# A change to a kernel

A Trainium2 kernel in raw Bass. Each change is traced through the code before it is run; then its result is given, and at the end why.

## The inputs

From the reference program:

~~~python
D_MODEL = 1024
BATCH = 1
SEQ = 256
DEPTH = 1
GRID_W = 64
CTX_LEN = 256
N_MIXERS = 2
MIXER_GDN = 0
MIXER_POOL = 1
N_DIRS = 2
GDN_HEADS = 8
GDN_HEAD_DIM = 128
GDN_KEY_DIM = GDN_HEADS * GDN_HEAD_DIM
GDN_VALUE_DIM = GDN_HEADS * GDN_HEAD_DIM
GDN_QKV_DIM = 2 * GDN_KEY_DIM + GDN_VALUE_DIM
GDN_AB_DIM = N_DIRS * 2 * GDN_HEADS
GDN_PROJ_DIM = GDN_QKV_DIM + GDN_VALUE_DIM + GDN_AB_DIM
CONV_W = 5
CHUNK = 64
POOL_WINDOWS = (2, 4, 8, 16)
POOL_GROUPS = len(POOL_WINDOWS)
POOL_GROUP_DIM = D_MODEL // POOL_GROUPS
N_EXPERTS = 16
EC_CAPACITY_FACTOR = 2
D_EXPERT = 2048
N_MOD = 6
RMS_EPS = 1e-6
DEPTH_2 = 2
Q_BLOCK = 128
D_RNN = 1024
N_RNN_BLOCKS = 8
RNN_BLOCK = D_RNN // N_RNN_BLOCKS
CONV_WIDTH = 4
LRU_C = 8.0
N_HEADS = 16
HEAD_DIM = 64
D_ATTN = N_HEADS * HEAD_DIM
D_FF = 2816
EPS = 1e-6
N_BRANCH = 2
OFF_LRU_X = 0
OFF_LRU_G = OFF_LRU_X + D_RNN
OFF_Q = OFF_LRU_G + D_RNN
OFF_K = OFF_Q + D_ATTN
OFF_V = OFF_K + D_ATTN
OFF_F = OFF_V + D_ATTN
def setup_inputs(seed=0):
    out = dict(first_inputs(seed))
    for name, value in second_inputs(seed + 1).items():
        if name != "x":
            out[name + "_2"] = value
    return out
def setup_inputs(seed=0):
    import zlib
    import numpy as np
    out = dict(_drawn_inputs(seed))
    spreads = {}
    factors = {'ctx': 4.091,
     'c_ctx': 8.0,
     'b_mod': 2.801,
     'norm_mix_g': 8.0,
     'norm_ffn_g': 8.0,
     'gdn_o_gain': 8.0,
     'g_ffn1_2': 4.462,
     'g_mix_2': 4.825,
     'b_gate_2': 8.0,
     'conv_b_2': 2.822,
     'b_a_2': 26.841,
     'b_x_2': 8.0,
     'g_q_2': 8.0,
     'g_k_2': 8.0,
     'g_ffn2_2': 5.088}
    for name, (base, spread) in spreads.items():
        noise = np.random.default_rng([zlib.crc32(name.encode()), seed]).standard_normal(out[name].shape)
        drawn = base * np.exp(spread * noise) if base else spread * noise
        out[name] = __import__('jax').numpy.asarray(drawn.astype(out[name].dtype))
    for name, factor in factors.items():
        out[name] = (out[name] * factor).astype(out[name].dtype)
    return out
~~~

## The kernel

This version passes the check below. Parts that the changes do not touch are left out, as marked.

~~~python
import math
from contextlib import ExitStack
import concourse.bass as bass
from concourse import mybir
ALU = mybir.AluOpType
ACT = mybir.ActivationFunctionType
F32 = mybir.dt.float32
AX_X = mybir.AxisListType.X
P = 128
D = 1024
KC = D // P
T = 256
# ... lines 13 to 19 left out
NRE = 10
# ... lines 21 to 23 left out
LAYERS = 2
FF = 2816
FC = FF // P
# ... lines 27 to 29 left out
C_ID = 0
# ... lines 31 to 42 left out
class Signals:
    def __init__(self, nc, ctx, stage, per_turn):
        self.per = per_turn
        self.sem = {n: ctx.enter_context(nc.semaphore(f"{stage}_{n}")) for n in per_turn}
        self.made = {n: 0 for n in per_turn}
    def next(self, name):
        self.made[name] += 1
        return self.sem[name]
    def value(self, turn, name, count):
        return turn * self.per[name] + count
    def close(self, turns=1):
        bad = {n: (m, self.per[n] * turns) for n, m in self.made.items() if m != self.per[n] * turns}
        assert not bad, bad
class Turns:
    def __init__(self, nc, ctx, stage, per_turn):
        self.per = per_turn
        self.sem = {n: ctx.enter_context(nc.semaphore(f"{stage}_{n}")) for n in per_turn}
        self.made = {n: 0 for n in per_turn}
    def next(self, name):
        self.made[name] += 1
        return self.sem[name]
    def at(self, turn, name, count=None):
        return self.per[name] * turn + (self.per[name] if count is None else count)
    def close(self, turns):
        bad = {n: (m, self.per[n] * turns) for n, m in self.made.items() if m != self.per[n] * turns}
        assert not bad, bad
def first_block_mixer(nc, env, ctx, tiles):
    a = env.inputs
    def sb(name, shape):
        return tiles.enter_context(nc.sbuf_tensor(name, shape, F32))
# ... lines 73 to 75 left out
    ring = env.ring
# ... lines 77 to 118 left out
    S, W, vs, vn = (space[:, 2048 + 512 * n:2560 + 512 * n].rearrange("p (x c) -> p x c", x=4) for n in range(4))
# ... lines 120 to 165 left out
    env.mix = pr
    env.oT = oT
    env.s_wo = s_wo
    env.s_h1 = s_h1
    env.s_hp = s_hp
    env.mixer_sems = [*rt.sem.values(), *hd.sem.values(), *pr.sem.values(), s_vec, s_x, s_ab, s_mod, *s_w, *s_wo, s_fsw, s_fsr, s_inw, s_xl, s_yl, s_h1, s_hp]
# ... lines 172 to 185 left out
    def sync(sp):
# ... lines 187 to 216 left out
        def mod_slab(h):
# ... lines 218 to 220 left out
            sp.dma_start(ring[:, 4, :].rearrange("p (k n) -> p k n", k=KC), w_mod[:, :, n * 512:(n + 1) * 512]).then_inc(s_mod, 16)
# ... lines 222 to 257 left out
        sp.dma_start(ring[:, NR - 1, :].rearrange("p (k n) -> p k n", k=KC), w_out[:, :, 0:512]).then_inc(s_wo[0], 16)
        sp.wait_ge(hd.sem["mod_ps"], HEADS)
        sp.dma_start(ring[:, 4, :].rearrange("p (k n) -> p k n", k=KC), w_out[:, :, 512:1024]).then_inc(s_wo[1], 16)
# ... lines 261 to 272 left out
    def tensor(pe):
# ... lines 274 to 300 left out
        for n in range(EARLY_MOD):
            pe.wait_ge(env.full[n], 16)
# ... lines 303 to 307 left out
            i.then_inc(env.slab_free, 1)
# ... lines 309 to 588 left out
    def scalar(act):
# ... lines 590 to 602 left out
        act.wait_ge(env.slab_free, EARLY_MOD)
# ... lines 604 to 740 left out
    def vector(dve):
# ... lines 742 to 750 left out
        nc.vector.tensor_scalar(stat[:, 2, :], stat[:, 0, :], 1.0 / D, EPS, ALU.mult, ALU.add).then_inc(pre.next("mean"), 1)
# ... lines 752 to 847 left out
        def pair(p):
# ... lines 849 to 860 left out
            for c in range(4):
                if c > 0:
                    for x, (hh, d) in enumerate(CHAINS):
                        t = tile_of(d, c)
                        gotp("kS_ps", p, 4 * (c - 1) + x + 1)
                        nc.vector.scalar_tensor_tensor(W[:, x, :], ps[4 + x][:, 0:P], col[:, par, hh, 1, 4 * d + t:4 * d + t + 1], bv[:, par, hh, d, t, :], ALU.mult, ALU.subtract).then_inc(pr.next("W"), 1)
                if c == 3:
                    continue
                for x, (hh, d) in enumerate(CHAINS):
# ... lines 870 to 872 left out
                        nc.vector.tensor_copy(S[:, x, :], ps[4 + x][:, 0:P]).then_inc(pr.next("S"), 1)
                    else:
                        nc.vector.scalar_tensor_tensor(S[:, x, :], S[:, x, :], gtexp[:, 2 * p + hh, d, t:t + 1], ps[4 + x][:, 0:P], ALU.mult, ALU.subtract).then_inc(pr.next("S"), 1)
# ... lines 876 to 881 left out
            for hh in range(2):
# ... lines 883 to 885 left out
                nc.vector.tensor_tensor(oh, oh, ps[(3, 1)[hh]][:, 0:T], ALU.subtract).then_inc(pr.next("o"), 1)
# ... lines 887 to 897 left out
        def added(m):
            return nc.vector.scalar_tensor_tensor(hT[:, m, :], ps[4 + m // 2][:, (m % 2) * T:(m % 2 + 1) * T], modT[:, 0, 16 + m:17 + m], hT[:, m, :], ALU.mult, ALU.add)
# ... lines 900 to 922 left out
        for d in range(2):
            nc.vector.tensor_tensor(gv[:, :, d, 0, :], ab[:, :, d, 0, :], dtb[:, d * 8:d * 8 + 8].unsqueeze(1).to_broadcast((P, 4, 8)), ALU.add)
# ... lines 925 to 928 left out
        nc.vector.scalar_tensor_tensor(gl[:], gy[:], 0.0, gl[:], ALU.max, ALU.add).then_inc(pre.next("softp"), 1)
# ... lines 930 to 942 left out
        nc.vector.tensor_tensor(gtail[:], gtot[:], gcum[:], ALU.subtract).then_inc(pre.next("gtail"), 1)
# ... lines 944 to 948 left out
        for p in range(PAIRS):
# ... lines 950 to 954 left out
            elif p == PAIRS - 2:
# ... lines 956 to 958 left out
                nc.vector.scalar_tensor_tensor(env.mcoef[:], modT[:, 0, 32:40], 1.0, vec[:, 72:80], ALU.add, ALU.mult).then_inc(rt.next("mcoef"), 1)
# ... lines 960 to 965 left out
    def gpsimd(pool):
        nc.gpsimd.memset(cact[:], 0.0).then_inc(pre.next("zeroed"), 1)
        pool.wait_ge(env.slab_free, 2)
        nc.gpsimd.memset(env.wrp, 0.0).then_inc(rt.next("wrp_zero"), 1)
        nc.gpsimd.memset(Y, 0.0)
        nc.gpsimd.memset(X, 0.0).then_inc(pre.next("zeroed"), 1)
        pool.wait_ge(env.slab_free, EARLY_MOD)
        for p in range(PAIRS):
            if p:
                pool.wait_ge(s_inw, 32 * p)
            flat = R.rearrange("p i j -> p (i j)")
            nc.gpsimd.memset(flat, 0.0).then_inc(pr.next("r_zero"), 1)
            pool.wait_ge(s_fsr, 32 * (p + 1))
            pool.wait_ge(pr.sem["r_zero"], pr.at(p, "r_zero"))
            nc.gpsimd.tensor_copy(F[32:64], RT[32:64].rearrange("p i j -> p j i")).then_inc(pr.next("f_low"), 1)
            pool.wait_ge(pr.sem["f_low"], pr.at(p, "f_low", 1))
            nc.gpsimd.memset(flat[:, 0:1024:33], 1.0).then_inc(pr.next("fs"), 1)
            for j in range(31):
                m, n = 31 - j, j + 1
                pool.wait_ge(pr.sem["fs"], pr.at(p, "fs", 2 * j + 1))
                t = outer[:, 0:m * n].rearrange("p (m n) -> p m n", m=m)
                nc.gpsimd.tensor_tensor(t, F[:, j + 1:, j:j + 1].to_broadcast((64, m, n)), R[:, j:j + 1, 0:n].to_broadcast((64, m, n)), ALU.mult).then_inc(pr.next("fs"), 1)
                pool.wait_ge(pr.sem["fs"], pr.at(p, "fs", 2 * j + 2))
                i = nc.gpsimd.tensor_tensor(R[:, j + 1:, 0:n], R[:, j + 1:, 0:n], t, ALU.subtract)
                if j < 30:
                    i.then_inc(pr.next("fs"), 1)
                else:
                    i.then_inc(pr.next("f_low"), 1)
            pool.wait_ge(pr.sem["f_low"], pr.at(p, "f_low"))
            nc.gpsimd.tensor_copy(RT, R.rearrange("p i j -> p j i")).then_inc(pr.next("inverses"), 1)
    def close():
        pre.close(1)
        rt.close(1)
        hd.close(HEADS)
        pr.close(PAIRS)
    return (sync, tensor, scalar, vector, gpsimd), close
GATE_UP_DOWN = (("g", 0), ("u", 0), ("g", 1), ("u", 1), ("g", 2), ("u", 2), ("g", 3), ("u", 3),
                ("d", 0), ("d", 1), ("d", 2), ("d", 3))
EXPERT_SLABS = len(GATE_UP_DOWN)
# ... lines 1005 to 1010 left out
def moe_prefetch(nc, env, sp, first, end):
    for i in range(first, end):
        env.load(sp, i, expert_slab(env, 0, i))
def first_block_moe(nc, env, ctx, tiles):
    a = env.inputs
    def sb(name, shape):
        return tiles.enter_context(nc.sbuf_tensor(name, shape, F32))
    const, ring, ps, hT, modT, vec = env.const, env.ring, env.ps, env.hT, env.modT, env.vec
# ... lines 1019 to 1021 left out
    GC = D // G
# ... lines 1023 to 1032 left out
    lgT = sb("logits_grouped", [P, T])
# ... lines 1034 to 1043 left out
    hid = beats[:, 0:512]
    hidT = beats[:, 512:1024].rearrange("p (c s) -> p c s", c=4)
    ys = beats[:, 1024:1024 + GC]
    pre = Signals(nc, ctx, "moe_pre", {n: 0 for n in (
        "h1", "late_ps", "utok_ps", "lgT", "lg_ps", "m_sq", "m_root", "m_self", "m_max", "m_exp", "m_aff", "utok_out",
        "rank_rows_ps", "ranks", "beat_ps", "zeroed", "picked", "xs_ps", "xs_out", "xs_out_a", "m_h2", "rows_zero")})
# ... lines 1050 to 1052 left out
    env.m_h2 = pre.sem["m_h2"]
    env.lvecs = ex.sem["lvecs"]
# ... lines 1055 to 1057 left out
    def slot_of(s):
        return ring[:, s, :] if s < NR else more[:, s - NR, :]
# ... lines 1060 to 1063 left out
    def layer_rows():
        found = []
        for l in range(LAYERS):
# ... lines 1067 to 1080 left out
    def sync(sp):
        rows = layer_rows()
        for e in range(EXPERTS):
            for i in range(NR if e == 0 else 0, EXPERT_SLABS):
                n = e * EXPERT_SLABS + i
                if n >= NRE:
                    sp.wait_ge(env.slab_free, freed(0, n - NRE + 1))
                src = expert_slab(env, e, i)
                sp.dma_start(slot_of(n % NRE).rearrange("p (k n) -> p k n", k=src.shape[1]), src).then_inc(env.full[n % NRE], 16)
# ... lines 1090 to 1098 left out
    def tensor(pe):
# ... lines 1100 to 1109 left out
        for m in range(KC):
            w = ring[:, NR - 1 if m < 4 else 4, :].rearrange("p (k n) -> p k n", k=KC)
# ... lines 1112 to 1161 left out
        first = pick[:, :, 0:4, :].rearrange("p t e s -> p t (e s)")
        for k in range(KC):
            i = chosen(first_bank(k), k, first)
# ... lines 1165 to 1169 left out
        for m in range(4):
            nc.tensor.matmul(ps[4 + m][:, 0:2], hid[:, 0:P], hid[:, 0:2], start=True, stop=False, skip_group_check=True)
        def column_groups(i, kk, out, x, cols, first, last):
            for c in range(G):
                ins = nc.tensor.matmul(out[32 * c:32 * c + 32, 0:cols], x, slot_of((q * EXPERT_SLABS + i) % NRE).rearrange("p (k n) -> p k n", k=2 if cols == 512 else 4)[:, kk, c * cols:(c + 1) * cols],
                                       start=first, stop=last, skip_group_check=True)
            return ins
        for q in range(EXPERTS):
            x = xg[:, q // 4 % 2, :, q % 4 * CAP:(q % 4 + 1) * CAP]
            if q % 4 in (1, 2) and q + 4 < EXPERTS:
                half = q % 4 - 1
                pe.wait_ge(ex.sem["pickg"], q // 4 + 1)
                for k in range(4 * half, 4 * half + 4):
                    ins = chosen(ps[2][:, (k % 4) * P:(k % 4 + 1) * P], k, pickg)
                ins.then_inc(ex.next("xg_ps"), 1)
            if q == EXPERTS - 1:
                pe.wait_ge(s_rows, 16 * 28)
                for l in range(LAYERS):
                    ins = nc.tensor.transpose(ps[2][:, l * P:l * P + NVL], env.rows[0:NVL, l, :], const[0:NVL, C_ID, 0:NVL])
                ins.then_inc(ex.next("lvecs_ps"), 1)
            for i, (kind, j) in enumerate(GATE_UP_DOWN):
                n = q * EXPERT_SLABS + i
                pe.wait_ge(env.full[n % NRE], 16 * ((n % NRE < EARLY_MOD) + n // NRE + 1))
                if kind == "d":
                    if j == 0:
                        pe.wait_ge(ex.sem["gsel"], q + 1)
                        for t in range(NT):
                            ins = nc.tensor.transpose(ps[3][:, 256 + t * P:256 + (t + 1) * P], gsel[:, t].rearrange("p g s -> p (g s)"), ident)
                        ins.then_inc(ex.next("gpT_ps"), 1)
# ... lines 1199 to 1203 left out
                        for c in range(4):
                            ins = nc.tensor.transpose(ps[2][:, c * P:(c + 1) * P], hid[:, c:512:4], ident)
                        ins.then_inc(ex.next("hidT_ps"), 1)
                        pe.wait_ge(ex.sem["hidT"], q + 1)
                    for kk in range(4):
                        ins = column_groups(i, kk, ps[3], hidT[:, kk, 32 * j:32 * j + 32], GC, j == 0 and kk == 0, j == 3 and kk == 3)
                else:
                    for kk in range(2):
                        ins = column_groups(i, kk, ps[0 if kind == "g" else 1], x[:, 2 * j + kk, :], 512, j == 0 and kk == 0, j == 3 and kk == 1)
                ins.then_inc(env.slab_free, 1)
            pe.wait_ge(ex.sem["gpT"], q + 1)
            pe.wait_ge(ex.sem["y_out"], q + 1)
            for half in range(2):
                for g in range(G):
                    ins = nc.tensor.matmul(ps[4 + g][:, half * T:(half + 1) * T], ys[32 * g:32 * g + 32, half * P:(half + 1) * P], gpT[32 * g:32 * g + 32, :],
                                           start=False, stop=False, skip_group_check=True)
            ins.then_inc(ex.next("comb_ps"), 1)
    def scalar(act):
# ... lines 1222 to 1247 left out
        for q in range(EXPERTS):
            act.wait_ge(env.slab_free, freed(q, slabs_through("g", 3) - EARLY_MOD))
# ... lines 1250 to 1254 left out
    def vector(dve):
        def link(ins):
            ins.then_inc(pre.next("m_self"), 1)
            dve.wait_ge(pre.sem["m_self"], pre.made["m_self"])
        dve.wait_ge(env.s_hp, KC)
        for m in range(KC):
            dve.wait_ge(env.s_h1, KC + m + 1)
            nc.vector.scalar_tensor_tensor(hT[:, m, :], late_bank(m), modT[:, 0, 16 + m:17 + m], hT[:, m, :], ALU.mult, ALU.add).then_inc(pre.next("h1"), 1)
        dve.wait_ge(pre.sem["lg_ps"], 1)
        dve.wait_ge(pre.sem["m_sq"], 4)
        link(nc.vector.tensor_tensor(rn[:, 0, :], ssq[:, 0, :], ssq[:, 1, :], ALU.add))
# ... lines 1266 to 1268 left out
        for t in range(NT):
            i = nc.vector.scalar_tensor_tensor(lg[:, t, :], lg[:, t, :], rn[:, 2, t:t + 1], env.cvec[:], ALU.mult, ALU.add)
# ... lines 1271 to 1291 left out
        link(nc.vector.tensor_tensor(cnt[:, 1].rearrange("p t (e q) -> p t e q", q=4), cnt[:, 0].rearrange("p t (e q) -> p t e q", q=4), ps[5][:, T:2 * T].rearrange("p (t q e) -> p t e q", t=NT, q=4)[:, :, 0:4, :], ALU.subtract))
# ... lines 1293 to 1295 left out
        for n in (0, 2):
            dve.wait_ge(pre.sem["xs_ps"], n + 1)
            for k in (2 * n, 2 * n + 1):
                i = nc.vector.tensor_scalar(xg[:, 0, k, :], first_bank(k), gain[:, 0, k // 2, k % 2:k % 2 + 1], gain[:, 1, k // 2, k % 2:k % 2 + 1], ALU.mult, ALU.add)
# ... lines 1300 to 1306 left out
        for q in range(EXPERTS):
# ... lines 1308 to 1312 left out
            elif q % 4 in (1, 2) and q + 4 < EXPERTS:
                dve.wait_ge(ex.sem["xg_ps"], q // 4 * 2 + q % 4)
                for k in range(4 * (q % 4 - 1), 4 * (q % 4)):
                    i = nc.vector.tensor_scalar(xg[:, (q // 4 + 1) % 2, k, :], ps[2][:, (k % 4) * P:(k % 4 + 1) * P], gain[:, 0, k // 2, k % 2:k % 2 + 1], gain[:, 1, k // 2, k % 2:k % 2 + 1], ALU.mult, ALU.add)
                i.then_inc(ex.next("xg"), 1)
            if q == EXPERTS - 1:
                dve.wait_ge(ex.sem["lvecs_ps"], 1)
                nc.vector.tensor_copy(env.vall[:], ps[2][:, 0:LAYERS * P].rearrange("p (l n) -> p l n", l=LAYERS)[:, :, 0:NVL]).then_inc(ex.next("lvecs"), 1)
            dve.wait_ge(ex.sem["silu_gate_done"], q + 1)
            dve.wait_ge(env.slab_free, freed(q, slabs_through("u", 3) - EARLY_MOD))
            nc.vector.tensor_tensor(hid, ps[1][:, :], sg, ALU.mult).then_inc(ex.next("hidden"), 1)
# ... lines 1324 to 1326 left out
            dve.wait_ge(env.slab_free, freed(q, slabs_through("d", 3) - EARLY_MOD))
# ... lines 1328 to 1330 left out
        nc.vector.tensor_scalar(env.gain0[:, 0, :], env.gain0[:, 0, :], EPS, None, ALU.add)
# ... lines 1332 to 1334 left out
        def weighted(m):
            nc.vector.scalar_tensor_tensor(hT[:, m, :], ps[4 + m // 2][:, (m % 2) * T:(m % 2 + 1) * T], modT[:, 0, 40 + m:41 + m], hT[:, m, :], ALU.mult, ALU.add).then_inc(pre.next("m_h2"), 1)
        env.weighted = weighted
    def gpsimd(pool):
        nc.gpsimd.memset(env.rows[:], 0.0).then_inc(pre.next("rows_zero"), 1)
        pool.wait_ge(pre.sem["beat_ps"], EXPERTS)
        nc.gpsimd.memset(hid[:, 0:P], 0.0).then_inc(pre.next("zeroed"), 1)
    def close():
        ex.close()
    return (sync, tensor, scalar, vector, gpsimd), close
# ... lines 1345 to 1369 left out
V_FFN, V_MIX, V_BG, V_CW, V_CB, V_BA, V_BX, V_LAM, V_GQ, V_GK, V_BF, NVL = (0, 96), 8, 16, 32, 64, 72, 80, 88, 104, 105, 106, 107
# ... lines 1371 to 1378 left out
def layer_slot(i):
    return (FIRST_SLOT + i) % NR
def layer_prefetch(nc, env, sp):
    for i in range(NR):
        sp.wait_ge(env.slab_free, EARLY_MOD + EXPERTS * EXPERT_SLABS - NRE + i + 1 if i < NR - FIRST_SLOT else SLABS_BEFORE - NR + i + 1)
        env.load(sp, layer_slot(i), layer_slab(env, 0, i))
def second_block(nc, env, out, ctx):
    def sb(name, shape):
        return ctx.enter_context(nc.sbuf_tensor(name, shape, F32))
    const, ring, ps, hT, vec = env.const, env.ring, env.ps, env.hT, env.vec
# ... lines 1389 to 1393 left out
    hid = sb("ffn_hidden", [P, FC, T])
    gates = hid[:, 0:16, :]
    Sx = hid[:, 16:22, :].rearrange("p a b -> p (a b)").rearrange("p (b h c) -> p b h c", b=2, h=2)
# ... lines 1397 to 1401 left out
    ig = sb("lru_i", [P, KC, T])
# ... lines 1403 to 1410 left out
    pT = (sb("probsT", [P, 384])[:], env.router[:])
    fg = sb("forget", [64 + AH, 3, T])
    cumt = sb("cum_tokens", [P, NT, AH])
    mx = sb("attn_stats", [P, 2, 3, NT, 2])
    xrow = r[:].rearrange("p k t -> p (k t)")
    s_out = env.s_out
# ... lines 1417 to 1423 stand in the diff
        "lam": 1, "ix": 4, "lru_act": 4, "lru": 4,
        "s_ps": 8, "s_masked": 8, "s_max": 8, "s_exp": 8, "p_norm": 8, "pT_ps": 16, "pT": 16, "o_ps": 8, "o_out": 8,
        "yl_ps": 2, "ml": 4, "ya_ps": 2, "m": 4, "wo_ps": 2})
    wsum = [[buf[:, 4 * half:4 * half + 4, :] for buf in pair for half in range(2)] for pair in
            ((qn, kn), (vtok[:].rearrange("p t (k n) -> p (t k) n", n=T), ig))]
    xsum = [xr[:].rearrange("p k (h t) -> p (k h) t", h=2)[:, 4 * i:4 * i + 4, :] for i in range(4)]
    kept = [[gl[:, 4 * par + i, :].rearrange("p (j t) -> p j t", j=2) for i in range(3)] for par in range(2)]
    UP = 2 * FF // 512
# ... lines 1432 to 1434 left out
    def quarter(s, i, t):
        c = 4 * s + 2 * i
        return c < FC, hid[:, c % FC:c % FC + 2, t * P:(t + 1) * P]
    def up_at(n, s, event):
        return 61 * n + 1 + 6 * (s - 1) + event
    def joined_at(n, s, event):
        return 30 * n + 3 * (s - 1) + event
# ... lines 1442 to 1450 stand in the diff
        return 22 * n + (2 if s == 5 else 2 + 4 * (s - 5))
    def full_at(layer, i):
        s = layer_slot(i)
        return layer * (16 * LAYER_SLABS // NR) + 16 * (len(range(s, EXPERTS * EXPERT_SLABS, NRE)) + (s < EARLY_MOD) + i // NR + 1)
    def sync(sp):
        base = SLABS_BEFORE - NR + 1
        for l in range(LAYERS):
            for i in range(NR if l == 0 else 0, LAYER_SLABS):
                sp.wait_ge(env.slab_free, l * LAYER_SLABS + base + i)
                env.load(sp, layer_slot(i), layer_slab(env, l, i))
# ... lines 1461 to 1465 left out
    def tensor(pe):
        for l in range(LAYERS):
            slab = [0]
            def take():
                i = slab[0]
                pe.wait_ge(env.full[layer_slot(i)], full_at(l, i))
                return ring[:, layer_slot(i), :]
            def used(ins):
                ins.then_inc(env.slab_free, 1)
                slab[0] += 1
            def first_slab(n, name):
                w = take()
                if n == 2:
                    pe.wait_ge(ly.sem["res"], ly.value(l, "res", 6))
                for k in range(KC):
                    if k == (4 if l == 0 and n == 0 else 3):
                        if l == 0 and n == 0:
                            pe.wait_ge(env.m_h2, KC)
# ... lines 1484 to 1513 left out
            def ffn(n):
                first_slab((0, 2)[n], "up_ps")
                for s in range(1, UP):
                    w = take().rearrange("p (k n) -> p k n", k=KC)
                    S1, S2, S3, S4 = wsum[s % 2]
# ... lines 1519 to 1528 left out
                    elif s > 2:
                        pe.wait_ge(ly.sem["joined"], ly.value(l, "joined", joined_at(n, s - 2, J_12)))
                        if quarter(s - 2, 1, 0)[0]:
                            pe.wait_ge(ly.sem["gate_act"], ly.value(l, "gate_act", gate_at(n, s - 2)))
                        else:
                            pe.wait_ge(ly.sem["hid"], ly.value(l, "hid", hid_at(n, s - 2)))
# ... lines 1535 to 1546 stand in the diff
                    product(Y, S4, uT[:, 4:8, P:]).then_inc(ly.next("up_ps"), 1)
                    pe.wait_ge(ly.sem["joined"], ly.value(l, "joined", joined_at(n, s, J_22)))
                    used(product(X, w[:, 4:8, 256:512], T4))
                pe.wait_ge(ly.sem["hid"], ly.value(l, "hid", hid_at(n, UP - 2)))
                k0 = 0
                while k0 < FC:
                    nk = LAYER_PLAN[slab[0]][3]
                    w = take()
                    pe.wait_ge(ly.sem["hid"], ly.value(l, "hid", hid_at(n, 5 + ((k0 + nk - 1) // 2 + 1) // 2)))
                    ends = k0 + nk == FC
                    for k, m in ([(k, m) for m in range(KC) for k in range(k0, FC)] if ends else [(k, m) for k in range(k0, k0 + nk) for m in range(KC)]):
                        i = nc.tensor.matmul(ps[4 + m // 2][:, (m % 2) * T:(m % 2 + 1) * T], w[:, (k - k0) * D + m * P:(k - k0) * D + (m + 1) * P], hid[:, k, :],
# ... lines 1559 to 1710 left out
        for half in range(2):
            for k in range(4 * half, 4 * half + 4):
                if k % 2 == 0:
                    pe.wait_ge(ly.sem["res"], ly.value(LAYERS - 1, "res", 8 + k // 2 + 1))
# ... lines 1715 to 1717 left out
    S_UP = (0, 11 + 8 + 17 + 6)
    S_DOWN_END = (11 + 8 - 1, LAYER_SLABS - 1)
    S_QK, S_F, S_V, S_LX, S_LG0, S_WA, S_WX, S_LG1, S_G, S_LO, S_AO, S_WO = 19, 23, 24, 26, 28, 29, 30, 31, 32, 36, 38, 40
    def bank_of_run(l, name, b, first_slab, before=0):
        if b % 2 == 0:
            return ly.sem[name], ly.value(l, name, before + b // 2 + 1)
        return env.slab_free, l * LAYER_SLABS + SLABS_BEFORE + first_slab + b // 2 + 1
    def through(l, i):
        return l * LAYER_SLABS + SLABS_BEFORE + i + 1
    def two(ap):
        return ap.rearrange("p (k t) -> p k t", k=2)
    def scalar(act):
        act.wait_ge(env.lvecs, 1)
        for l in range(LAYERS):
            vl = vall[:, l, :]
            def first_norm():
                for k in range(KC):
                    act.wait_ge(env.m_h2, k + 1)
# ... lines 1736 to 1746 left out
            def norm(n):
                for c in range(4):
                    act.wait_ge(ly.sem["res"], ly.value(l, "res", 4 * (n - 1) + c + 1))
# ... lines 1750 to 1752 left out
            def ffn(n):
                for b in range(2):
                    act.wait_ge(ly.sem["gate_sc"], ly.value(l, "gate_sc", 2 * n + b + 1))
                    nc.scalar.activation(hid[:, 2 * b:2 * b + 2, :], hid[:, 2 * b:2 * b + 2, :], ACT.Silu).then_inc(ly.next("gate_act"), 1)
                for s in range(1, UP):
                    X, Y = (two(ps[3 * (s % 2) + i][:, 0:T]) for i in range(2))
                    def copied(event, dst, src):
                        act.wait_ge(ly.sem["up_ps"], ly.value(l, "up_ps", up_at(n, s, event)))
                        nc.scalar.activation(dst, src, ACT.Copy).then_inc(ly.next("up_copy"), 1)
                    def gate_joined(i, t, event):
                        gate, dst = quarter(s, i, t)
                        if gate:
                            act.wait_ge(ly.sem["joined"], ly.value(l, "joined", joined_at(n, s, event)))
                            nc.scalar.activation(dst, dst, ACT.Silu).then_inc(ly.next("gate_act"), 1)
# ... lines 1767 to 1774 left out
                    if gate:
                        act.wait_ge(env.slab_free, through(l, S_UP[n] + s))
                        nc.scalar.activation(dst, X, ACT.Silu).then_inc(ly.next("gate_act"), 1)
# ... lines 1778 to 1830 left out
            def lg_out(b):
                act.wait_ge(ly.sem["lg_ps"], ly.value(l, "lg_ps", b // 2 + 1)) if b % 2 == 0 else act.wait_ge(env.slab_free, through(l, (S_LG0, S_LG1)[b // 2]))
                nc.scalar.activation(gl[:, 2 * b:2 * b + 2, :], two(ps[b][:, :]), ACT.Gelu_apprx_tanh).then_inc(ly.next("lgelu"), 1)
            def rx_out(which):
                dst, bias, name, dn, s = ((r, V_BA, "ra_ps", "r", S_WA), (ig, V_BX, "ix_ps", "i", S_WX))[which]
                for b in range(4):
                    act.wait_ge(ly.sem[name], ly.value(l, name, b + 1)) if b < 3 else act.wait_ge(env.slab_free, through(l, s))
# ... lines 1838 to 1906 left out
    def vector(dve):
        for l in range(LAYERS):
            vl = vall[:, l, :]
            def link(ins):
                ins.then_inc(ly.next("l_self"), 1)
                dve.wait_ge(ly.sem["l_self"], ly.made["l_self"])
            def first_gained(k):
                dve.wait_ge(env.m_h2, k + 1)
                nc.vector.tensor_scalar(ug[:, k, :], hT[:, k, :], env.gain0[:, 1, k:k + 1], None, ALU.mult).then_inc(ly.next("ug"), 1)
            def gained(n, c):
                gain = (None, vl[:, V_MIX:V_MIX + KC], vl[:, V_FFN[1]:V_FFN[1] + KC], vall[:, (l + 1) % LAYERS, V_FFN[0]:V_FFN[0] + KC])[n]
                dve.wait_ge(ly.sem["res"], ly.value(l, "res", 4 * (n - 1) + c + 1))
# ... lines 1919 to 1929 left out
            def norm(n):
                if l or n:
                    for half in range(2):
                        dve.wait_ge(ly.sem["nsq"], ly.value(l, "nsq", 4 * n + 2 * half + 2))
                        i = nc.vector.tensor_tensor(sqn[:, 4 * half:4 * half + 2, :], sqn[:, 4 * half:4 * half + 2, :], sqn[:, 4 * half + 2:4 * half + 4, :], ALU.add)
                    i.then_inc(ly.next("nred"), 1)
                    dve.wait_ge(ly.sem["nred"], ly.value(l, "nred", 2 * n + 1))
                    nc.vector.tensor_tensor(sqn[:, 0:2, :], sqn[:, 0:2, :], sqn[:, 4:6, :], ALU.add).then_inc(ly.next("nred"), 1)
                dve.wait_ge(ly.sem["nroot"], ly.value(l, "nroot", n + 1))
                link(nc.vector.reciprocal(rnb[:, 0:T], rnb[:, 0:T]))
                for k in range(KC):
                    nc.vector.tensor_tensor(uT[:, k, :], ug[:, k, :], rnb[:, 0:T], ALU.mult).then_inc(ly.next("xn"), 1)
# ... lines 1942 to 1974 stand in the diff
                    nc.vector.tensor_tensor(hid[:, 2 * b:2 * b + 2, :], two(ps[b][:, :]), rn2, ALU.mult).then_inc(ly.next("gate_sc"), 1)
                for s in range(1, UP):
                    X, Y, Z = (two(ps[3 * (s % 2) + i][:, 0:T]) for i in range(3))
                    p1, u2, p5 = kept[s % 2]
                    def joined(i, t, event, produced, copied, src, own):
                        gate, dst = quarter(s, i, t)
                        dve.wait_ge(ly.sem["up_ps"], ly.value(l, "up_ps", up_at(n, s, produced)))
                        dve.wait_ge(ly.sem["up_copy"], ly.value(l, "up_copy", copied_at(n, s, copied)))
                        nc.vector.tensor_tensor(dst if gate else own, src, own, ALU.add).then_inc(ly.next("joined"), 1)
                        if not gate:
# ... lines 1985 to 1995 stand in the diff
                    if not gate:
                        dve.wait_ge(env.slab_free, through(l, S_UP[n] + s))
                        nc.vector.tensor_tensor(dst, X, dst, ALU.mult).then_inc(ly.next("hid"), 1)
                    if n == 0 and s == 1:
# ... lines 2000 to 2008 stand in the diff
                    ins.then_inc(ly.next("res"), 1)
                    if c >= 1 and (n == 0 or l < LAYERS - 1):
                        gained((1, 3)[n], c - 1)
                if n == 0 or l < LAYERS - 1:
                    gained((1, 3)[n], 3)
# ... lines 2014 to 2018 left out
            def lam_end():
                dve.wait_ge(ly.sem["lru_act"], ly.value(l, "lru_act", 1))
                link(nc.vector.tensor_scalar(lam[:, 1, :], lam[:, 2, :], 2.0, None, ALU.add))
# ... lines 2022 to 2024 left out
                link(nc.vector.tensor_scalar(lam[:, 3, :], lam[:, 2, :], 2.0 / 17, 2.0 / 15, ALU.mult, ALU.add))
                for odd in (13, 11, 9, 7, 5, 3, 1):
                    link(nc.vector.tensor_tensor(lam[:, 3, :], lam[:, 3, :], lam[:, 2, :], ALU.mult))
                    link(nc.vector.tensor_scalar(lam[:, 3, :], lam[:, 3, :], 2.0 / odd, None, ALU.add))
                link(nc.vector.tensor_tensor(lam[:, 3, :], lam[:, 3, :], lam[:, 1, :], ALU.mult))
                link(nc.vector.scalar_tensor_tensor(lam[:, 2, :], lam[:, 0, :], 0.0, lam[:, 3, :], ALU.max, ALU.add))
# ... lines 2031 to 2038 stand in the diff
                        first_gained(k - 1)
                first_gained(KC - 1)
            lam_begin()
            norm(0)
            ffn(0)
# ... lines 2044 to 2053 left out
            dve.wait_ge(env.slab_free, through(l, S_F))
            nc.vector.tensor_scalar(fg[0:AH, 0, :], ps[6][0:AH, 0:T], vl[0:AH, V_BF:V_BF + 1], None, ALU.add).then_inc(ly.next("f_in"), 1)
            dve.wait_ge(ly.sem["f_act"], ly.value(l, "f_act", 3))
            link(nc.vector.scalar_tensor_tensor(fg[0:AH, 0, :], fg[0:AH, 0, :], 0.0, fg[0:AH, 1, :], ALU.min, ALU.subtract))
            link(nc.vector.tensor_tensor_scan(fg[0:AH, 1, :], const[0:AH, C_ONES2:C_ONES2 + 2, :].rearrange("p a b -> p (a b)"), fg[0:AH, 0, :], 0.0, ALU.mult, ALU.add))
# ... lines 2059 to 2061 left out
            def taps(b):
                dve.wait_ge(ly.sem["xr0"], ly.value(l, "xr0", b + 1))
                for j in range(3):
                    o = 3 - j
                    for m in range(2):
                        n = 2 * b + m
                        i = nc.vector.scalar_tensor_tensor(xr[:, n, o:T], ps[b][:, m * T:(m + 1) * T - o], vl[:, V_CW + 8 * j + n:V_CW + 8 * j + n + 1], xr[:, n, o:T], ALU.mult, ALU.add)
# ... lines 2069 to 2072 left out
            def masked(p):
# ... lines 2074 to 2077 left out
                for hh in range(2):
                    h = 2 * p + hh
                    nc.vector.scalar_tensor_tensor(sx[:, hh, 0:P], ps[4 + hh][:, 0:P], cumt[:, 0, h:h + 1], const[:, C_CAUSAL + 1, :], ALU.add, ALU.add)
                    i = nc.vector.scalar_tensor_tensor(sx[:, hh, P:384], ps[4 + hh][:, P:384], cumt[:, 1, h:h + 1], const[:, C_CAUSAL:C_CAUSAL + 2, :].rearrange("p a b -> p (a b)"), ALU.add, ALU.add)
# ... lines 2082 to 2092 left out
            def lru(c):
# ... lines 2094 to 2097 left out
                link(nc.vector.scalar_tensor_tensor(r[:, sl, :], la[:, sl, :], 1.0, r[:, sl, :], ALU.add, ALU.mult))
                link(nc.vector.tensor_tensor(ig[:, sl, :], ig[:, sl, :], r[:, sl, :], ALU.mult))
                for n in (2 * c, 2 * c + 1):
                    i = nc.vector.tensor_tensor_scan(r[:, n, :], la[:, n, :], ig[:, n, :], 0.0, ALU.mult, ALU.add)
# ... lines 2102 to 2116 left out
            for c in range(4):
                dve.wait_ge(ly.sem["i"], ly.value(l, "i", c + 1))
                if c == 3:
                    dve.wait_ge(env.slab_free, through(l, S_WX))
# ... lines 2121 to 2132 left out
            normed(7)
            lru(3)
            for b in range(4):
                dve.wait_ge(*bank_of_run(l, "yl_ps", b, S_LO))
                nc.vector.tensor_tensor(gates[:, 2 * b:2 * b + 2, :], gates[:, 2 * b:2 * b + 2, :], two(ps[b][:, :]), ALU.mult).then_inc(ly.next("ml"), 1)
            for b in range(4):
# ... lines 2139 to 2146 stand in the diff
                if b >= 1:
                    gained(2, b - 1)
            gained(2, 3)
            norm(2)
            ffn(1)
# ... lines 2152 to 2160 stand in the diff
    env = Env()
    env.inputs = inputs
    with ExitStack() as ctx:
        env.ctx = ctx
        def sb(name, shape):
            return ctx.enter_context(nc.sbuf_tensor(name, shape, F32))
        env.const = sb("const_masks", [P, N_SHARED, P])
        env.ring = sb("slab_ring", [P, NR, SLAB])
        env.hT = sb("hT", [P, KC, T])
        env.modT = sb("modT", [P, 2, 48])
        env.vec = sb("vec_cols", [P, 216])
        env.eps = sb("eps_col", [P, 2])
        env.router = sb("router_then_probs", [P, 384])
        env.wr = env.router[:, 0:KC * EXPERTS].rearrange("p (k e) -> p k e", k=KC)
        env.wrp = env.router[:, KC * EXPERTS:].rearrange("p (k e) -> p k e", k=KC)
        env.mcoef = sb("moe_coef", [P, KC])
        env.cvec = sb("shift_logits", [P, EXPERTS])
        env.rows = sb("layer_vec_rows", [P, LAYERS, P])
        env.vall = sb("layer_vecs_all", [P, LAYERS, NVL])
        env.gain0 = sb("first_gains", [P, 2, KC])
        env.ps = [ctx.enter_context(nc.psum_tensor(f"bank{i}", [P, 512], F32)) for i in range(8)]
        env.full = [ctx.enter_context(nc.semaphore(f"slot_full{i}")) for i in range(NRE)]
        env.s_out = ctx.enter_context(nc.semaphore("out_stored"))
        env.slab_free = env.ctx.enter_context(nc.semaphore("slab_free"))
        def load(eng, slot, src):
            k, n = src.shape[1], src.shape[2]
            eng.dma_start(env.ring[:, slot, 0:k * n].rearrange("p (k n) -> p k n", k=k), src).then_inc(env.full[slot], 16)
        env.load = load
        env.moe_prefetch = lambda sp, first, end: moe_prefetch(nc, env, sp, first, end)
        env.layer_prefetch = lambda sp: layer_prefetch(nc, env, sp)
        with ExitStack() as mixer_ctx, ExitStack() as tiles:
            mixer, mixer_close = first_block_mixer(nc, env, mixer_ctx, tiles)
            tiles.close()
            moe, moe_close = first_block_moe(nc, env, ctx, tiles)
        dense, dense_close = second_block(nc, env, out, ctx)
        with nc.Block() as block:
            @block.sync
            def _(sp):
                mixer[0](sp)
                moe[0](sp)
                dense[0](sp)
            @block.tensor
            def _(pe):
                mixer[1](pe)
                moe[1](pe)
                dense[1](pe)
            @block.scalar
            def _(act):
                mixer[2](act)
                moe[2](act)
                dense[2](act)
            @block.vector
            def _(dve):
                mixer[3](dve)
                moe[3](dve)
                dense[3](dve)
            @block.gpsimd
# ... lines 2218 to 2223 stand in the diff
def constants():
    import numpy as np
    i = np.arange(P)[:, None]
    j = np.arange(P)[None, :]
    low, up = i > j, i < j
    big = np.float32(3e38) / 4
# ... lines 2230 to 2252 left out
def kernel(**inputs):
# ... lines 2254 to 2263 left out
    aps["const"] = nc.dram_tensor("in_masks", arrays["in_masks"].shape, _mybir.dt.float32, kind="ExternalInput").ap()
# ... lines 2265 to 2268 left out
~~~

## The check

Each version is built for the chip and then run in the instruction-level simulator with its race detector on. The run must end, and the outputs must be finite and agree with the reference within bounds. A version can fail by a data race, a semaphore race, a deadlock, NaN or inf, wrong values, a read of memory that it has not written, or a refusal by the build. The simulator fills memory that was never written with NaN and refuses most reads of bytes that still belong to an earlier tile.

## Change 1, to the kernel above

~~~diff
--- before.py
+++ after.py
@@ -1417,7 +1417,7 @@
     pre = Signals(nc, ctx, "out", {"first_sum_ps": 0, "first_root": 0, "first_self": 0, "first_x": 0, "outT_ps": 0, "out_rows": 0, "out_rows_a": 0})
     ly = Signals(nc, ctx, "layer", {
         "l_self": 76, "lam_x": 1, "ug": 24, "gate_sc": 4, "down_ps": 6, "q_sc": 2, "nsq": 12, "nsum_ps": 3, "nred": 6, "nroot": 3, "xn": 24,
-        "up_ps": 122, "gate_act": 40, "hid": 44, "sums": 88, "up_copy": 60, "joined": 60, "res": 12,
+        "up_ps": 122, "gate_act": 40, "hid": 44, "xsums": 8, "wsums": 80, "up_copy": 60, "joined": 60, "res": 12,
         "qk_ps": 4, "qk_sq": 8, "qk_sum_ps": 8, "qk_root": 8, "qk_norm": 8, "v_ps": 2, "v_out": 4,
         "f_in": 1, "f_act": 3, "cum": 1, "cumT_ps": 1, "cumt": 1,
         "lx_ps": 2, "xr0": 4, "xr": 4, "ra_ps": 3, "r": 4, "ix_ps": 3, "i": 4, "lg_ps": 2, "lgelu": 4, "g_ps": 4, "gate": 8,
@@ -1442,9 +1442,9 @@
     def copied_at(n, s, event):
         return 30 * n + 3 * (s - 1) + event
     def wsum_at(n, s, event):
-        return 44 * n + (event if s == 1 else 8 + 4 * (s - 2) + event)
+        return 40 * n + 4 * (s - 1) + event
     def xsum_at(n, event):
-        return 44 * n + 4 + event
+        return 4 * n + event
     def gate_at(n, s):
         return 20 * n + min(2 + 4 * s, 20)
     def hid_at(n, s):
@@ -1535,12 +1535,14 @@
                     product(X, w[:, 0:4, 0:256], uT[:, 0:4, 0:P], start=True).then_inc(ly.next("up_ps"), 1)
                     product(Z, w[:, 4:8, 0:256], uT[:, 4:8, 0:P], start=True).then_inc(ly.next("up_ps"), 1)
                     if s == 1:
-                        pe.wait_ge(ly.sem["sums"], ly.value(l, "sums", xsum_at(n, 2)))
-                    pe.wait_ge(ly.sem["sums"], ly.value(l, "sums", wsum_at(n, s, 2)))
+                        pe.wait_ge(ly.sem["xsums"], ly.value(l, "xsums", xsum_at(n, 2)))
+                    pe.wait_ge(ly.sem["wsums"], ly.value(l, "wsums", wsum_at(n, s, 2)))
                     pe.wait_ge(ly.sem["up_copy"], ly.value(l, "up_copy", copied_at(n, s, C_P1)))
                     product(X, S2, T2).then_inc(ly.next("up_ps"), 1)
                     product(Y, S1, T1, start=True).then_inc(ly.next("up_ps"), 1)
-                    pe.wait_ge(ly.sem["sums"], ly.value(l, "sums", xsum_at(n, 4) if s == 1 else wsum_at(n, s, 4)))
+                    if s == 1:
+                        pe.wait_ge(ly.sem["xsums"], ly.value(l, "xsums", xsum_at(n, 4)))
+                    pe.wait_ge(ly.sem["wsums"], ly.value(l, "wsums", wsum_at(n, s, 4)))
                     pe.wait_ge(ly.sem["up_copy"], ly.value(l, "up_copy", copied_at(n, s, C_U2)))
                     product(X, S3, T3).then_inc(ly.next("up_ps"), 1)
                     pe.wait_ge(ly.sem["up_copy"], ly.value(l, "up_copy", copied_at(n, s, C_P5)))
@@ -1942,33 +1944,17 @@
                 if n != 1:
                     xsums(n // 2)
             def summed(ins):
-                ins.then_inc(ly.next("sums"), 1)
+                ins.then_inc(ly.next("xsums"), 1)
             def xsums(n):
                 dve.wait_ge(ly.sem["xn"], ly.value(l, "xn", 16 * n + 8))
                 B11, B12, B21, B22 = (uT[:, 4 * i:4 * i + 4, t * P:(t + 1) * P] for i in range(2) for t in range(2))
                 T1, T2, T3, T4 = xsum
                 summed(nc.vector.tensor_tensor(T1, B12, B11, ALU.subtract))
-                dve.wait_ge(ly.sem["sums"], ly.value(l, "sums", xsum_at(n, 1)))
+                dve.wait_ge(ly.sem["xsums"], ly.value(l, "xsums", xsum_at(n, 1)))
                 summed(nc.vector.tensor_tensor(T2, B22, T1, ALU.subtract))
                 summed(nc.vector.tensor_tensor(T3, B22, B12, ALU.subtract))
-                dve.wait_ge(ly.sem["sums"], ly.value(l, "sums", xsum_at(n, 2)))
+                dve.wait_ge(ly.sem["xsums"], ly.value(l, "xsums", xsum_at(n, 2)))
                 summed(nc.vector.tensor_tensor(T4, B21, T2, ALU.subtract))
-            def wsums(ll, n, s, first):
-                i = S_UP[n] + s
-                w = ring[:, layer_slot(i), :].rearrange("p (k n) -> p k n", k=KC)
-                A11, A21, A12, A22 = (w[:, 4 * h:4 * h + 4, f * 256:(f + 1) * 256] for h in range(2) for f in range(2))
-                S1, S2, S3, S4 = wsum[s % 2]
-                if first:
-                    dve.wait_ge(env.full[layer_slot(i)], full_at(ll, i))
-                    if s > 2:
-                        dve.wait_ge(env.slab_free, through(ll, i - 2))
-                    summed(nc.vector.tensor_tensor(S1, A21, A22, ALU.add))
-                    dve.wait_ge(ly.sem["sums"], ly.value(ll, "sums", wsum_at(n, s, 1)))
-                    summed(nc.vector.tensor_tensor(S2, S1, A11, ALU.subtract))
-                else:
-                    summed(nc.vector.tensor_tensor(S3, A11, A21, ALU.subtract))
-                    dve.wait_ge(ly.sem["sums"], ly.value(ll, "sums", wsum_at(n, s, 2)))
-                    summed(nc.vector.tensor_tensor(S4, A12, S2, ALU.subtract))
             def ffn(n):
                 for b in range(2):
                     dve.wait_ge(*bank_of_run(l, "up_ps", b, S_UP[n], 61 * n))
@@ -1985,11 +1971,7 @@
                             dve.wait_ge(ly.sem["gate_act"], ly.value(l, "gate_act", 20 * n + (1 if s == 5 else 20)))
                             dve.wait_ge(ly.sem["joined"], ly.value(l, "joined", joined_at(n, s, event)))
                             nc.vector.tensor_tensor(dst, own, dst, ALU.mult).then_inc(ly.next("hid"), 1)
-                    if s + 1 < UP:
-                        wsums(l, n, s + 1, True)
                     joined(0, 0, J_11, E_P2, C_P1, Z, p1)
-                    if s + 1 < UP:
-                        wsums(l, n, s + 1, False)
                     joined(1, 1, J_22, E_P7, C_P5, X, p5)
                     joined(0, 1, J_12, E_P3, C_U2, Y, u2)
                     gate, dst = quarter(s, 1, 0)
@@ -2000,9 +1982,6 @@
                         lam_end()
                     if n == 0 and l == 0 and s == 2:
                         first_x()
-                if n == 1 and l < LAYERS - 1:
-                    wsums(l + 1, 0, 1, True)
-                    wsums(l + 1, 0, 1, False)
                 for c in range(4):
                     dve.wait_ge(ly.sem["down_ps"], ly.value(l, "down_ps", 3 * n + c + 1)) if c < 3 else dve.wait_ge(env.slab_free, through(l, S_DOWN_END[n]))
                     ins = nc.vector.scalar_tensor_tensor(hT[:, 2 * c:2 * c + 2, :], two(ps[4 + c][:, :]), 0.5, hT[:, 2 * c:2 * c + 2, :], ALU.mult, ALU.add)
@@ -2031,8 +2010,6 @@
                 nc.vector.tensor_scalar(lam[:, 3, :], lam[:, 2, :], -LRU_C, None, ALU.mult)
                 nc.vector.tensor_scalar(lam[:, 4, :], lam[:, 2, :], LRU_C / 2, None, ALU.mult).then_inc(ly.next("lam"), 1)
             if l == 0:
-                wsums(0, 0, 1, True)
-                wsums(0, 0, 1, False)
                 for k in range(KC):
                     env.weighted(k)
                     if k >= 1:
@@ -2139,8 +2116,6 @@
                 dve.wait_ge(*bank_of_run(l, "ya_ps", b, S_AO))
                 link(nc.vector.tensor_tensor(gates[:, 8 + 2 * b:10 + 2 * b, :], gates[:, 8 + 2 * b:10 + 2 * b, :], two(ps[4 + b][:, :]), ALU.mult))
                 nc.vector.tensor_tensor(xr[:, 2 * b:2 * b + 2, :], gates[:, 2 * b:2 * b + 2, :], gates[:, 8 + 2 * b:10 + 2 * b, :], ALU.add).then_inc(ly.next("m"), 1)
-            wsums(l, 1, 1, True)
-            wsums(l, 1, 1, False)
             for b in range(4):
                 dve.wait_ge(*bank_of_run(l, "wo_ps", b, S_WO))
                 nc.vector.tensor_tensor(hT[:, 2 * b:2 * b + 2, :], two(ps[b][:, :]), hT[:, 2 * b:2 * b + 2, :], ALU.add).then_inc(ly.next("res"), 1)
@@ -2152,9 +2127,28 @@
         for half in range(2):
             dve.wait_ge(pre.sem["outT_ps"], half + 1)
             nc.vector.tensor_copy(xrow[:, half * 512:(half + 1) * 512], ps[half][:, :]).then_inc(pre.next("out_rows"), 1)
+    def gpsimd(pool):
+        def summed(ins):
+            ins.then_inc(ly.next("wsums"), 1)
+        pool.wait_ge(env.m_h2, 1)
+        for l in range(LAYERS):
+            for n in range(2):
+                for s in range(1, UP):
+                    i = S_UP[n] + s
+                    w = ring[:, layer_slot(i), :].rearrange("p (k n) -> p k n", k=KC)
+                    A11, A21, A12, A22 = (w[:, 4 * h:4 * h + 4, f * 256:(f + 1) * 256] for h in range(2) for f in range(2))
+                    S1, S2, S3, S4 = wsum[s % 2]
+                    pool.wait_ge(env.full[layer_slot(i)], full_at(l, i))
+                    pool.wait_ge(env.slab_free, through(l, i - 2))
+                    summed(nc.gpsimd.tensor_tensor(S1, A21, A22, ALU.add))
+                    pool.wait_ge(ly.sem["wsums"], ly.value(l, "wsums", wsum_at(n, s, 1)))
+                    summed(nc.gpsimd.tensor_tensor(S2, S1, A11, ALU.subtract))
+                    summed(nc.gpsimd.tensor_tensor(S3, A11, A21, ALU.subtract))
+                    pool.wait_ge(ly.sem["wsums"], ly.value(l, "wsums", wsum_at(n, s, 2)))
+                    summed(nc.gpsimd.tensor_tensor(S4, A12, S2, ALU.subtract))
     def close():
         ly.close(LAYERS)
-    return (sync, tensor, scalar, vector), close
+    return (sync, tensor, scalar, vector, gpsimd), close
 class Env:
     pass
 def build(nc, inputs, out):
@@ -2218,6 +2212,7 @@
             def _(pool):
                 mixer[4](pool)
                 moe[4](pool)
+                dense[4](pool)
         mixer_close()
         moe_close()
         dense_close()
~~~

### Trace

1. Hunks in order.
   - Semaphores: `sums` (88) splits into `xsums` (8) and `wsums` (80).
   - Index functions: `wsum_at` becomes `40n+4(s-1)+event`, and `xsum_at` becomes `4n+event`.
   - PE: the waits in `ffn` split over the two names.
   - Vector: `summed` increments `xsums`; `wsums` and its calls go from the `s` loop, the end of `ffn(1)`, the start of layer 0, and the point before the wo residual.
   - Pool: a new `gpsimd` computes S1 to S4 from ring slabs into `wsum[s%2]` (vtok/ig for odd s, qn/kn for even s).
   - Build: the tuple grows, and `dense[4](pool)` follows `moe[4](pool)`.

2. Counts. `UP = 2*2816/512 = 11`, so s runs 1 to 10. That is 10 trips × 4 × 2 ffns = 80 `wsums` per layer. `xsums` runs for norm 0 and norm 2, which is 4 × 2 = 8. `ly.close(LAYERS)` is met. `wsum_at(0,1,1)=1`, `wsum_at(0,10,4)=40`, `wsum_at(1,1,1)=41` and `wsum_at(1,10,4)=80`: contiguous and in Pool's program order. `xsum_at(1,4)=8` is the last. The counts hold.

3. PE waits. At s=1 the old single wait for `xsum_at(n,4)` also covered the W sums, because Vector made them earlier. Is that cover lost? The new lines wait for `xsums` 4 under `if s == 1` and for `wsums` `wsum_at(n,s,4)` on every s. S2 and S1 are consumed after event 2, S3 and S4 after event 4. For s > 1 the T tiles are already final. Every operand is covered.

4. Order of Pool increments. S1 completes and is waited for at event 1; S2 and S3 are then issued back to back, followed by a wait for event 2. Could S1 + S3 satisfy it before S2? The Trainium skill's GPSIMD page says a core starts instruction N+1 after finishing its share of N, and an instruction completes when all eight cores are done. So S3's completion cannot precede S2's, and count 2 means S1 and S2. The page also warns of stale reads across cores. Here S2 reads S1, and S4 reads S2, on the same partitions, and each has a semaphore wait before it as well. S3 reads only the ring. No hazard remains among the four.

5. Operand legality. `A11` to `A22` are `[P,4,256]` views of an SBUF slab in fp32, and S1 to S4 are `[P,4,256]` SBUF views. `tensor_tensor` with add and subtract already runs on Pool in the mixer's inverse. Nothing touches PSUM, which Pool cannot reach. Legal.

6. Reuse of `wsum` inside an ffn. Take n=0, s=3, i=3: Pool waits for `through(l,1)`, which is slab 1 freed. PE frees slab s by `used(product(X, w[:, 4:8, 256:512], T4))`, issued after the S2, S1, S3 and S4 products of that s. Matmuls complete in program order, so the old S tiles have been read. At s=10, `through(l,8)` works the same way.

7. Reuse across phases.
   - n=1, s=1: i=43, so `through(l,41)`. With `S_WO=40` and `S_UP[1]=42`, slab 41 is the last wo slab. Before it, attention has read vtok on PE. Vector's `lru(3)`, the last reader of `ig`, precedes the `ml` and `m` writes that produce the wo operand `xr`. The lines where PE waits on `m` are left out, but wo cannot use its operand otherwise, and Vector's own reads of the wo banks came after that in the old order.
   - n=1, s=2: `through(l,42)`, later still, for qn/kn.
   - l=1, n=0, s=1: `through(1,-1)` equals LAYER_SLABS + SLABS_BEFORE, the last slab of layer 0. Both S sets were used up well before it.
   - After n=0, s=10, PE has waited for `wsums` 40 before leaving the up loop, so no Pool write can be pending when the qk phase writes qn.

   The removed Vector position is thus replaced by `slab_free`.

8. First trip, l=0, n=0, s=1. vtok and ig may lie over the expert phase's released tiles. Pool waits for `m_h2` 1, `full` of slab 1, and `through(0,-1)` = SLABS_BEFORE. The old code wrote them on Vector before `weighted(0)`; Pool now writes after `weighted(0)` has completed, with PE's expert slabs freed. Are the last combine matmuls, which read `ys` and `gpT` after the last slab is freed, done? `weighted(0)` reads bank 4, which they accumulate. The wait before it is in left-out lines, but the removed `wsums(0,0,1)` block held only a `full` wait, on a load gated by `slab_free`, so it could not have supplied that order. Pool is ordered later than the old writer was.

9. Recycled semaphores. Mixer semaphores are freed before `second_block` allocates, so `ly` names may reuse them, and the clearing code is left out. Can a Pool increment come before a clear? The old first increment, on Vector, came after the same `full_at(0,1)` wait; Pool has that wait plus `m_h2`, which follows Vector's earlier work. Nothing weaker is visible. Whether one more semaphore fits cannot be totalled; the growth is one.

10. Ring reads against reloads. The slab for i is reloaded only after `slab_free` for slab i. PE's increment there comes after its wait for `wsum_at(n,s,4)`, so all four Pool instructions have finished with `w`. The `full` value waited for is the one PE uses for the same slab, and no later load can enter before that release.

11. Deadlock. Pool at s needs slab s-2 freed; PE at s needs Pool's s. For s=1 that is the previous slab run, for s=2 it is slab 0, whose `first_slab` uses no S. At l=1, Pool's `full` wait needs loads gated only by PE's releases. `m_h2` comes from Vector, which no longer waits for any W sum. No cycle forms.

12. Waits lost from Vector. The removed block held `full_at(ll,i)` and `through(ll,i-2)`, at iteration s covering slab s-1. What else leaned on them? `joined` has its own `up_ps` and `up_copy` waits, and its product has `gate_act` and `joined` waits. The last quarter waits for `through(l, S_UP[n]+s)`. For s > 2, reuse of `kept` and of the banks is gated by PE's wait for `joined_at(n, s-2, J_12)` together with its wait for `gate_act` or `hid` of s-2. `xsums` writes `xr` after `norm`, which follows residual reads of all wo banks, so PE's reads of `xr` are over. Nothing leaned on the removed lines.

13. Weighing. The riskiest access is Pool overwriting vtok/ig at n=1, s=1, now off Vector's program order; `pool.wait_ge(env.slab_free, through(l, i - 2))` closes it with slab 41. The first trip is closed by `m_h2` with SLABS_BEFORE. What remains is unseen: a leftover use of `sums` in unprinted lines, or the semaphore pool. The forecast is a pass.

Verdict before the run: it passes the check (chance of passing: 86 in 100).

### Result

The version passed the check. It also gave the right result on a Trainium2 chip.

## Why change 1 passed

A near version failed with a data race:

~~~text
RaceCondition: Single-core race (core 0)
WRITE(lru_i) without proper synchronization with prior op READ(logits_grouped) which is PE instruction #4129, but this WRITE is only synchronized with PE instructions through #4124.
Prior Instruction I-5952 :  PE Matmult out=[dt.float32@bank4_set+256:[[512, 128], [1, 256]]] in=[dt.float32@logits_grouped_set:[[256, 32], [1, 256]], dt.float32@beaten_then_hidden_set+1152:[[1536, 32], [1, 128]]] start_tensor_calc=False stop_tensor_calc=False tile_size=(32, 128) tile_position=(0, 0) 
[cut]
~~~

From that version to this one:

~~~diff
--- before.py
+++ after.py
@@ -2131,4 +2131,5 @@
         def summed(ins):
             ins.then_inc(ly.next("wsums"), 1)
+        pool.wait_ge(env.m_h2, 1)
         for l in range(LAYERS):
             for n in range(2):
~~~

The first Pool write is where it could most easily have broken: l=0, n=0, s=1 writes S1 to S4 into `vtok` and `ig` ("lru_i").

Before it, `through(l, i - 2)` is `through(0,-1)` = `SLABS_BEFORE`. That releases Pool at the last expert slab's `ins.then_inc(env.slab_free, 1)`. PE then still issues the combine matmuls, which read `gpT` and `ys` and carry no `slab_free`.

Besides Pool's own waits on `wsums`, the near version's `gpsimd` had only the `full` and `slab_free` waits. Its message says WRITE(lru_i) was ordered with PE only through #4124, against #4129, a matmul into bank4+256 reading logits_grouped and beaten_then_hidden. That fits the combine with half=1, g=0, five matmuls after #4124 if #4124 carries the last slab release (likely; its text is not printed).

The added line is `pool.wait_ge(env.m_h2, 1)`. `m_h2` rises in `weighted(0)`, which reads columns 0 to 255 of the combined bank 4 on Vector. The racing matmul's cover comes from Vector's wait on `comb_ps`, which the last combine matmul raises. The wait that orders Vector after `comb_ps` is not printed, but the pass shows the chain is complete. In the earlier kernel Vector itself wrote these tiles in `wsums(0, 0, 1, True)` (S1 and S2) and `wsums(0, 0, 1, False)` (S3 and S4, the ones in `ig`), just before `weighted(0)`, so its own order protected them (likely through that same unseen wait).

The rule, two engines need a semaphore chain covering the last reader, comes from the skill pages; the message applies it.

The trace in hindsight. Step 8 decided it: it asked whether the combine matmuls after the last slab release are done, and closed that by `m_h2` through `weighted(0)`. The near version's race is exactly that pair.

One statement in step 8 is false: "held only a `full` wait". Between them, the two removed calls held that wait and two waits on `sums`, for events 1 and 2. Those are Vector's own counts, so the conclusion stands.

The reason step 8 gives first, that `weighted(0)` reads bank 4, is too weak: a read supplies no order by itself, and the combine matmuls with g=1 to 3 write banks 5 to 7, which `weighted(0)` does not read. The order rests on the unprinted wait.

Step 5 is also false in one detail: the mixer's inverse runs `tensor_tensor` on Pool with `ALU.mult` and `ALU.subtract`, not with add. The Trainium skill's GPSIMD engine reference describes a `TENSOR_TENSOR` add there, so the operands are still legal.

Step 13 named n=1, s=1 as riskiest; the near version broke on the first trip, which step 13 also closed.

Steps 7, 8 and 9 rested partly on left-out lines: PE's wait on `m`, Vector's wait after the combine, the clearing of semaphores. The pass settles these for the simulator, and the right result on the chip agrees.

To carry over. When writes move to another engine, check whether the semaphore they now wait on is raised by the last reader of the overlaid bytes, or only after it; a slab-release count says nothing about matmuls issued after the release.
